# A change to a kernel

A Trainium2 kernel in raw Bass. Each change is traced through the code before it is run; then its result is given, and at the end why.

## The inputs

From the reference program:

~~~python
D_MODEL = 1024
BATCH = 1
SEQ = 1024
DEPTH = 1
CHUNK = 64
HEAD_DIM = 64
A_Q_HEADS = 8
A_KV_HEADS = 2
A_GROUP = A_Q_HEADS // A_KV_HEADS
A_WINDOW = 128
A_BAND = A_WINDOW // CHUNK
B_HEADS = 8
B_LEFT_CHUNKS = 8
B_BAND = B_LEFT_CHUNKS + 1
B_REL_CLIP = 256
T5_BUCKETS = 32
T5_MAX_DIST = 128
D_FF = 4 * D_MODEL
EPS = 1e-6
SCALE = HEAD_DIM ** -0.5
NEG = -1e30
A_Q_W = A_Q_HEADS * HEAD_DIM
A_KV_W = A_KV_HEADS * HEAD_DIM
B_W = B_HEADS * HEAD_DIM
MIX_W = A_Q_W + B_W
IN_W = A_Q_W + 2 * A_KV_W + 3 * B_W
kernel_name = "hybrid_swa_sink_chunked_relbias_block"
_drawn_inputs = setup_inputs
def setup_inputs(seed: int = 0) -> dict:
    key = jax.random.key(seed)
    ks = jax.random.split(key, 14)
    f32 = jnp.float32
    nrm = lambda k, shp, sc: jax.random.normal(k, shp, f32) * sc
    return {
        "x": nrm(ks[0], (BATCH, SEQ, D_MODEL), 1.0),
        "w_in": nrm(ks[1], (DEPTH, D_MODEL, IN_W), D_MODEL ** -0.5),
        "b_in": nrm(ks[2], (DEPTH, IN_W), 0.02),
        "w_out": nrm(ks[3], (DEPTH, MIX_W, D_MODEL), MIX_W ** -0.5),
        "sinks": nrm(ks[4], (DEPTH, A_Q_HEADS), 0.5),
        "t5_bias": nrm(ks[5], (T5_BUCKETS, A_Q_HEADS), 0.2),
        "rel_table": nrm(ks[6], (DEPTH, 2 * B_REL_CLIP + 1, B_HEADS), 0.2),
        "g_pre_mix": 1.0 + nrm(ks[7], (DEPTH, D_MODEL), 0.05),
        "g_post_mix": 1.0 + nrm(ks[8], (DEPTH, D_MODEL), 0.05),
        "g_pre_mlp": 1.0 + nrm(ks[9], (DEPTH, D_MODEL), 0.05),
        "g_post_mlp": 1.0 + nrm(ks[10], (DEPTH, D_MODEL), 0.05),
        "w_up": nrm(ks[11], (DEPTH, D_MODEL, D_FF), D_MODEL ** -0.5),
        "w_down": nrm(ks[12], (DEPTH, D_FF, D_MODEL), D_FF ** -0.5),
    }
def setup_inputs(seed=0):
    import zlib
    import numpy as np
    out = dict(_drawn_inputs(seed))
    spreads = {}
    factors = {'sinks': 8.0}
    for name, (base, spread) in spreads.items():
        noise = np.random.default_rng([zlib.crc32(name.encode()), seed]).standard_normal(out[name].shape)
        drawn = base * np.exp(spread * noise) if base else spread * noise
        out[name] = __import__('jax').numpy.asarray(drawn.astype(out[name].dtype))
    for name, factor in factors.items():
        out[name] = (out[name] * factor).astype(out[name].dtype)
    return out
~~~

## The kernel

This version passes the check below. Parts that the changes do not touch are left out, as marked.

~~~python
import math
from contextlib import ExitStack
import numpy as np
import concourse.bass as bass
from concourse import mybir
P = 128
D = 1024
SEQ = 1024
T = SEQ // P
KT = D // P
HD = 64
FF = 4 * D
# ... lines 13 to 16 left out
NPROJ = 18
AK, AV, BV, BQ, BK = 4, 5, 6, 10, 14
FC = 256
NCH = FF // FC
# ... lines 21 to 35 left out
def build(nc, x, w_in, b_in, w_out, sinks, t5, rel, g_pre_mix, g_post_mix, g_pre_mlp, g_post_mlp,
# ... lines 37 to 39 left out
    def sb(name, kb, shape, dt=F32):
        return nc.alloc_sbuf_tensor_at(name, shape, dt, offset=base + int(kb * 1024))
    def sem(name):
        return ctx.enter_context(nc.semaphore(name))
    with ctx:
        win_raw = sb("win_raw", 0, [P, 2, KT, P])
        win_hi = sb("win_hi", 8, [P, 2, KT, P], F32R)
        win_lo = sb("win_lo", 16, [P, 2, KT, P], F32R)
        x_all = sb("x_all", 24, [P, T, D])
# ... lines 49 to 54 stand in the diff
        arow = sb("arow", 179, [8, LA])
        wo_hi = sb("wo_hi", 0, [P, KT, D], F32R)
        wo_lo = sb("wo_lo", 32, [P, KT, D], F32R)
        qst = sb("qst", 96, [P, 2, 2, SEQ])
        vst = sb("vst", 112, [P, 2, T, P])
        bias_a = sb("bias_a", 123, [P, 2, 2, A_KEYS * P])
# ... lines 61 to 67 left out
        wo_raw = sb("wo_raw", 200, [P, D])
        h2_hi = sb("h2_hi", 64, [P, KT, SEQ], F32R)
        h2_lo = sb("h2_lo", 96, [P, KT, SEQ], F32R)
        xr = sb("xr", 128, [P, 2, D])
        hs = sb("hs", 136, [P, 2, D])
        mixr_hi = sb("mixr_hi", 144, [P, 2, KT, P], F32R)
        mixr_lo = sb("mixr_lo", 152, [P, 2, KT, P], F32R)
        up_raw = sb("up_raw", 160, [P, KT, FC])
        gy = sb("gy", 200, [P, D])
        y = sb("y", 0, [P, T, D])
        up_hi = sb("up_hi", 32, [P, KT, FC], F32R)
        up_lo = sb("up_lo", 40, [P, KT, FC], F32R)
        up1_hi = sb("up1_hi", 0, [P, KT, FC], F32R)
# ... lines 81 to 86 stand in the diff
        relu = sb("relu", 176, [P, 2, 512])
        usq = sb("usq", 180, [P, 2, 512])
        dn_raw = sb("dn_raw", 184, [P, 2, D])
        gf = sb("gf", 192, [P, D])
        ident = sb("ident", 206.5, [P, P])
        small = sb("small", 207, [P, 160])
        bcol = small[:, 0:18]
        g1 = small[:, 18:26]
        g2 = small[:, 26:34]
        sink = small[:, 34:42]
        ss1, std1, var1, ya1, rs1 = (small[:, 42 + 8 * n:50 + 8 * n] for n in range(5))
        nmax = small[:, 82:84]
        rsum = small[:, 86:88]
        rinv = small[:, 90:92]
        ss2, std2, var2, ya2, rs2 = (small[:, 92 + 4 * n:96 + 4 * n] for n in range(5))
# ... lines 102 to 108 stand in the diff
        def score_bank(n, group_a):
# ... lines 110 to 115 stand in the diff
        a_rep = nc.dram_tensor("bias_a_rep", (8, P, LA), F32).ap()
        b_rep = nc.dram_tensor("bias_b_rep", (8, P, LB), F32).ap()
        x1_dram = nc.dram_tensor("x1_rows", (SEQ, D), F32).ap()
        s_const = sem("const_landed")
        s_x = [sem(f"x_landed{n}") for n in range(T)]
        s_tab = sem("tables_landed")
        s_rows = sem("bias_rows_ready")
        s_rowst = sem("bias_rows_stored")
        s_rep = sem("bias_rows_replicated")
        s_id = sem("ident_ready")
        s_sink = sem("sink_ready")
# ... lines 127 to 133 stand in the diff
        s_g1 = sem("g1_landed")
        s_xn = sem("xn_ready")
        s_t1 = sem("x_transposed")
        s_h1hi = sem("h1_hi_ready")
        s_h1lo = sem("h1_lo_ready")
        s_win = [sem(f"win_landed{n}") for n in range(2)]
        s_winhi = sem("win_hi_ready")
        s_winlo = sem("win_lo_ready")
        s_proj = sem("proj_done")
        s_pev = sem("proj_stored")
# ... lines 144 to 164 left out
        s_gy = sem("gy_landed")
# ... lines 166 to 184 left out
        s_dnhi = sem("dn_hi_ready")
        s_dnlo = sem("dn_lo_ready")
        s_ub = sem("up_bank_done")
# ... lines 188 to 191 left out
        s_d = sem("down_tile_done")
        s_yadd = sem("y_added")
        s_gf = sem("gf_landed")
        s_xf = [sem(f"xf_landed{n}") for n in range(2)]
        s_ssf = sem("sumsq3_ready")
        s_stdf = sem("std3_ready")
# ... lines 198 to 203 stand in the diff
            nc.vector.reciprocal(ya, std).then_inc(chain, 1)
            dve.wait_ge(chain, done + 2)
            nc.vector.tensor_tensor(rs, ya, ya, ALU.mult).then_inc(chain, 1)
            dve.wait_ge(chain, done + 3)
            nc.vector.tensor_tensor(rs, rs, var, ALU.mult).then_inc(chain, 1)
            dve.wait_ge(chain, done + 4)
            nc.vector.tensor_scalar(rs, rs, -0.5, 1.5, ALU.mult, ALU.add).then_inc(chain, 1)
            dve.wait_ge(chain, done + 5)
            nc.vector.tensor_tensor(rs, rs, ya, ALU.mult).then_inc(chain, 1)
        STEP = 6
        block = ctx.enter_context(nc.Block())
        @block.sync
        def _(sp):
            def load_x(g):
                for t in (2 * g, 2 * g + 1):
                    sp.dma_start(x_all[:, t], x[t * P:(t + 1) * P, :]).then_inc(s_x[t], 16)
            load_x(0)
            sp.dma_start(g1, g_pre_mix).then_inc(s_g1, 16)
            sp.dma_start(win_raw[:, 0], w_in[0]).then_inc(s_win[0], 16)
            load_x(1)
            load_x(2)
            sp.dma_start(win_raw[:, 1], w_in[1]).then_inc(s_win[1], 16)
            load_x(3)
            sp.dma_start(relrow[:, 0:513], rel).then_inc(s_tab, 16)
            sp.dma_start(t5row[:], t5).then_inc(s_tab, 16)
# ... lines 229 to 241 stand in the diff
                    sp.wait_ge(s_winlo, 2 * i + s + 1)
                    sp.dma_start(win_raw[:, s], w_in[bass.ds(j, 1)].rearrange("a p k n -> (a p) k n")
                                 ).then_inc(s_win[s], 16)
            def stage_scores(p):
                s = p % 2
                for hh in range(2):
# ... lines 248 to 256 left out
            def stage_values(p):
                s, kv = p % 2, p // 2
                if p < 4:
                    for hh in range(2):
                        sp.dma_start(vst[:, s, :, 64 * hh:64 * hh + 64],
                                     v_tok[:, 0, :, 64 * kv:64 * kv + 64]).then_inc(s_vst[s], 16)
                else:
# ... lines 264 to 270 stand in the diff
            sp.wait_ge(s_vd, 5)
            stage_values(0)
            stage_values(1)
            sp.dma_start(wo_raw[:], w_out[0:P, :]).then_inc(s_wo, 16)
            for p in range(8):
                if p >= 4:
                    for n in range(2 * (p - 4) + 1, 2 * (p - 4) + 3):
# ... lines 278 to 280 left out
                        else:
                            sp.dma_start(up_raw[:], w_up[0]).then_inc(s_up, 16)
                            sp.dma_start(gy[:], bass.AP(g_post_mix.tensor, 0, [[0, P], [1, D]])).then_inc(s_gy, 16)
# ... lines 284 to 290 left out
            with sp.Fori(0, T // 2 - 1) as i:
# ... lines 292 to 299 left out
            sp.dma_start(dn_raw[:], w_down[0]).then_inc(s_dn, 16)
            sp.dma_start(gf[:], bass.AP(g_post_mlp.tensor, 0, [[0, P], [1, D]])).then_inc(s_gf, 16)
# ... lines 302 to 305 left out
            def load_dn(c):
                sp.wait_ge(s_dnhi, c)
                sp.wait_ge(s_dnlo, c)
                sp.dma_start(dn_raw[:], w_down[bass.ds(c, 1)].rearrange("a p k n -> (a p) k n")
# ... lines 310 to 317 left out
            with sp.Fori(2, NCH) as c:
                nxt = sp.snap(c)
                load_up(nxt)
                load_dn(nxt)
            for t in range(T):
                if t >= 2:
                    sp.wait_ge(s_o, t - 1)
                sp.dma_start(xf[:, t % 2], x1_dram[t * P:(t + 1) * P, :]).then_inc(s_xf[t % 2], 16)
# ... lines 326 to 332 stand in the diff
        def _(pool):
            nc.gpsimd.memset(ident[:], 0.0).then_inc(s_id, 1)
            pool.wait_ge(s_id, 1)
            nc.gpsimd.affine_select(out=ident[:], in_=ident[:], compare_op=ALU.not_equal, fill=1.0, base=0,
                                    pattern=[[-1, P]], channel_multiplier=1).then_inc(s_id, 1)
            pool.wait_ge(s_tab, 32)
            for lo, hi, b in t5_runs():
                last = nc.gpsimd.tensor_scalar(arow[:, lo:hi], t5row[:, b:b + 1].to_broadcast([8, hi - lo]),
                                               -1.0, None, ALU.mult)
            last.then_inc(s_rows, 1)
# ... lines 343 to 346 left out
            pool.wait_ge(s_proj, NPROJ)
            for p in range(8):
# ... lines 349 to 355 left out
                    nc.gpsimd.memset(qst[64:128, s, 0], 0.0).then_inc(s_zero, 1)
                pool.wait_ge(s_bl[s], 32 * (p // 2 + 1))
                if p < 4:
                    nc.gpsimd.memset(bias_a[0:64, s, :, 0:64], -NEG)
                    nc.gpsimd.memset(bias_a[0:64, s, :, 192:256], -NEG)
                    nc.gpsimd.memset(bias_a[64:128, s, :, 0:128], -NEG).then_inc(s_bm, 1)
# ... lines 362 to 368 stand in the diff
                nc.gpsimd.tensor_tensor(y[:, t], y[:, t], xf[:, s], ALU.add).then_inc(s_o, 1)
        @block.scalar
# ... lines 371 to 405 stand in the diff
            with act.Fori(0, NPROJ // 2 - 1) as i:
                for s in range(2):
                    act.wait_ge(s_proj, 2 * i + s + 1)
                    nc.scalar.activation(qkv[:, 2 * i + s, :], two(4 + 2 * s), ACT.Identity,
                                         bias=bcol[:, bass.ds(2 * i + s, 1)],
                                         scale=scol[:, bass.ds(2 * i + s, 1)]).then_inc(s_pev, 1)
                    win_hi_tile(s, 16 * i + 32)
            for j in range(NPROJ - 2, NPROJ):
# ... lines 414 to 419 stand in the diff
                                     ACT.Copy).then_inc(s_va, 1)
            def attention(base, group_a, first_pair):
                w = A_KEYS if group_a else B_KEYS
                def exp(n):
                    t, hh = (n % UNITS) // 2, n % 2
                    c0 = (w - min(t + 1, w)) * P
                    act.wait_ge(s_nm, base + n + 1)
                    if group_a:
                        src, dst = score_a[:, n % 4, c0:], prob_a[:, n % 4, c0:]
                    else:
                        src = dst = prob_b[:, n % 3, c0:]
                    nc.scalar.activation(dst, src, ACT.Exp, bias=nmax[:, hh:hh + 1], scale=-1.0,
                                         accum_out=rsum[:, hh:hh + 1]).then_inc(s_exp, 1)
                def store_mix(n):
                    t, hh, pair = (n % UNITS) // 2, n % 2, n // UNITS
                    if hh == 1 and t % 4 == 3:
                        g = t // 4
                        act.wait_ge(s_pv, base + n + 1)
                        nc.scalar.activation(
                            mix[:, first_pair + pair + (0 if group_a else 4), g * 512:g * 512 + 512],
                            ps[:, 6 + g, :], ACT.Copy).then_inc(s_mix, 1)
                exp(0)
                for n in range(2 * UNITS):
# ... lines 443 to 447 left out
                    if group_a:
                        nc.scalar.activation(probT[:, n % 4, 0:nk * P], ps[:, 4 + n % 2, 0:nk * P], ACT.Copy
                                             ).then_inc(s_pta, 1)
                    else:
                        half = nk // 2 * P
                        nc.scalar.activation(probT[:, n % 4, half:nk * P], ps[:, 5, 0:nk * P - half], ACT.Copy
# ... lines 454 to 456 left out
                    if not group_a and hh == 0:
                        kt, q = 2 * (first_pair + pair) + t // 4, t % 4
                        cols = slice(q * 256, q * 256 + 256)
                        if q == 0:
                            act.wait_ge(s_wo, 16 * (kt + 1))
                        nc.scalar.activation(wo_hi[:, kt, cols], wo_raw[:, cols], ACT.Copy).then_inc(s_wohi, 1)
                store_mix(2 * UNITS - 1)
            with act.Fori(0, 2) as i:
                attention(2 * UNITS * i, True, 2 * i)
            with act.Fori(0, 2) as i:
                attention(4 * UNITS + 2 * UNITS * i, False, 2 * i)
            def mix_hi(t, s):
                nc.scalar.activation(mixr_hi[:, s], mix[:, :, bass.ts(t, P)], ACT.Copy).then_inc(s_mh, 1)
            def h2_hi_tile(t):
                act.wait_ge(s_t2, t + 1)
                nc.scalar.activation(h2_hi[:, :, bass.ts(t, P)], blocks(two(4)), ACT.Copy).then_inc(s_h2hi, 1)
            def out_norm(t, s, between, before_h):
                act.wait_ge(s_y, t + 1)
                nc.scalar.activation(two(6), two(2 * s), ACT.Square, accum_out=ss2[:, s:s + 1]).then_inc(s_ssq, 1)
                act.wait_ge(s_ssq, 2 * t + 1)
                nc.scalar.activation(std2[:, s:s + 1], ss2[:, s:s + 1], ACT.Sqrt, bias=epsc, scale=1.0 / D
# ... lines 478 to 480 left out
                nc.scalar.activation(two(6), xr[:, s], ACT.Square, accum_out=ss2[:, 2 + s:3 + s]).then_inc(s_ssq, 1)
                act.wait_ge(s_ssq, 2 * t + 2)
                nc.scalar.activation(std2[:, 2 + s:3 + s], ss2[:, 2 + s:3 + s], ACT.Sqrt, bias=epsc, scale=1.0 / D
                                     ).then_inc(s_std2, 1)
                before_h()
                act.wait_ge(s_ch2, STEP * (2 * t + 2))
                nc.scalar.activation(hs[:, s], xr[:, s], ACT.Copy, scale=rs2[:, 2 + s:3 + s]).then_inc(s_h, 1)
            def nothing():
                pass
            def up_hi_chunk(c, dst=up_hi):
                act.wait_ge(s_up, 16 * (c + 1))
                for k in range(KT):
                    last = nc.scalar.activation(dst[:, k], up_raw[:, k], ACT.Copy, scale=g2[:, k:k + 1])
                last.then_inc(s_uphi, 1)
# ... lines 495 to 500 left out
            with act.Fori(1, T // 2 - 1) as i:
# ... lines 502 to 506 left out
                    out_norm(t, s, other_tiles, nothing)
            def last_tiles():
                h2_hi_tile(T - 4)
                act.wait_ge(s_wofree, 1)
                up_hi_chunk(0)
# ... lines 512 to 520 stand in the diff
                    act.wait_ge(s_ub, 4 * c + b + 1)
                    nc.scalar.activation(relu[:, b % 2], ps[:, b, :], ACT.Relu).then_inc(s_relu, 1)
                    act.wait_ge(s_usq, 4 * c + b + 1)
                    nc.scalar.activation(u_hi[slot][:, ft, blk * 512:blk * 512 + 512], usq[:, b % 2], ACT.Copy
                                         ).then_inc(s_uhi, 1)
            u_hi_banks(0, 0, (0, 1))
            up_hi_chunk(1, up1_hi)
            u_hi_banks(0, 0, (2, 3))
            for s in range(2):
                act.wait_ge(s_x1st[s], 16 * (T // 2))
            def mlp_step(c, slot, last_up):
# ... lines 532 to 539 stand in the diff
            mlp_step(0, 1, False)
            with act.Fori(0, (NCH - 4) // 2) as i:
                for s in range(2):
# ... lines 543 to 549 stand in the diff
                                     accum_out=ss1[:, t:t + 1]).then_inc(s_ssf, 1)
                act.wait_ge(s_ssf, t + 1)
                nc.scalar.activation(std1[:, t:t + 1], ss1[:, t:t + 1], ACT.Sqrt, bias=epsc, scale=1.0 / D
                                     ).then_inc(s_stdf, 1)
        @block.vector
        def _(dve):
            nc.vector.memset(epsc, EPS).then_inc(s_ch1, 1)
            nc.vector.memset(scol, 1.0).then_inc(s_scol, 1)
            dve.wait_ge(s_scol, 1)
            nc.vector.memset(scol[:, 0:AK], -SCALE).then_inc(s_scol, 1)
            nc.vector.memset(scol[:, BQ:BK], -SCALE).then_inc(s_scol, 1)
            def win_lo_tile(s, ready):
                dve.wait_ge(s_winhi, ready)
                for k in range(KT):
                    last = nc.vector.scalar_tensor_tensor(
                        out=win_lo[:, s, k], in0=win_raw[:, s, k], scalar=g1[:, k:k + 1],
                        in1=win_hi[:, s, k].bitcast(F32), op0=ALU.mult, op1=ALU.subtract)
                last.then_inc(s_winlo, 1)
            def normalize_x(g):
                two_cols = slice(2 * g, 2 * g + 2)
                dve.wait_ge(s_std1, g + 1)
                rstd(dve, s_ch1, 1 + STEP * g, ss1[:, two_cols], std1[:, two_cols], var1[:, two_cols],
                     ya1[:, two_cols], rs1[:, two_cols])
                dve.wait_ge(s_ch1, 1 + STEP * (g + 1))
                for t in (2 * g, 2 * g + 1):
                    nc.vector.tensor_scalar(x_all[:, t], x_all[:, t], rs1[:, t:t + 1], None, ALU.mult
                                            ).then_inc(s_xn, 1)
            def h1_lo_tiles(g):
# ... lines 578 to 584 stand in the diff
            normalize_x(1)
            h1_lo_tiles(0)
            h1_lo_tiles(1)
            normalize_x(2)
            win_lo_tile(1, 2)
            normalize_x(3)
# ... lines 591 to 596 left out
            with dve.Fori(0, NPROJ // 2 - 1) as i:
                for s in range(2):
                    win_lo_tile(s, 2 * i + s + 3)
            for v in range(5):
                dve.wait_ge(s_vt, 2 * v + 2)
                nc.vector.tensor_copy(v_tok[:, v, 4:8, :].rearrange("p t d -> p (t d)"), ps[:, 2 * (v % 2) + 1, :]
                                      ).then_inc(s_vd, 1)
            def attention(base, group_a, first_pair):
                w = A_KEYS if group_a else B_KEYS
                def scores(n):
# ... lines 607 to 615 left out
                    nc.vector.memset(spare[:, n % 2:n % 2 + 1], 0.0)
                    nc.vector.tensor_tensor_reduce(
                        (score_a[:, n % 4] if group_a else prob_b[:, n % 3])[:, c0:c1],
                        score_bank(n, group_a)[:, 0:c1 - c0], (bias_a if group_a else bias_b)[:, pair, hh, c0:c1], 1.0,
                        pairsink[:, 2 * pair + hh:2 * pair + hh + 1] if group_a else 3.0e38, ALU.add, ALU.min,
# ... lines 621 to 631 left out
                def copy_transposed(n):
                    nk = min((n % UNITS) // 2 + 1, w)
                    half = nk // 2 * P
                    if nk > 1:
                        dve.wait_ge(s_pt, base + n + 1)
                        nc.vector.tensor_copy(probT[:, n % 4, 0:half], ps[:, 4, 0:half]).then_inc(s_ptd, 1)
                if group_a:
                    nc.vector.tensor_copy(pairsink[:], sink[:, bass.ds(2 * first_pair, 4)]).then_inc(s_psink, 1)
                    dve.wait_ge(s_psink, base_body[0] + 1)
                    nc.vector.memset(spare[:, 2:3], 0.0)
# ... lines 642 to 645 left out
                for n in range(2 * UNITS):
# ... lines 647 to 655 left out
                    if not group_a and hh == 0:
                        kt, q = 2 * (first_pair + pair) + t // 4, t % 4
                        cols = slice(q * 256, q * 256 + 256)
                        dve.wait_ge(s_wohi, 4 * kt + q + 1)
                        last = nc.vector.tensor_tensor(wo_lo[:, kt, cols], wo_raw[:, cols],
                                                       wo_hi[:, kt, cols].bitcast(F32), ALU.subtract)
                        if q == 3:
                            last.then_inc(s_wolo, 1)
            base_body = [0]
            dve.wait_ge(s_sink, 1)
            with dve.Fori(0, 2) as i:
                base_body[0] = i
                attention(2 * UNITS * i, True, 2 * i)
            with dve.Fori(0, 2) as i:
                attention(4 * UNITS + 2 * UNITS * i, False, 2 * i)
            def mix_lo(t, s):
                dve.wait_ge(s_mh, t + 1)
                nc.vector.tensor_tensor(mixr_lo[:, s], mix[:, :, bass.ts(t, P)], mixr_hi[:, s].bitcast(F32),
                                        ALU.subtract).then_inc(s_ml, 1)
            def h2_lo_tile(t):
                dve.wait_ge(s_h2hi, t + 1)
                cols = bass.ts(t, P)
                nc.vector.tensor_tensor(h2_lo[:, :, cols], blocks(two(4)), h2_hi[:, :, cols].bitcast(F32),
                                        ALU.subtract).then_inc(s_h2lo, 1)
            def out_norm(t, s, landed, between, before_rstd):
                one, two_ = slice(s, s + 1), slice(2 + s, 3 + s)
                dve.wait_ge(s_std2, 2 * t + 1)
                rstd(dve, s_ch2, 2 * STEP * t, ss2[:, one], std2[:, one], var2[:, one], ya2[:, one], rs2[:, one])
                dve.wait_ge(s_ch2, 2 * STEP * t + STEP)
                if not isinstance(t, int) or t >= 2:
                    dve.wait_ge(s_t2, t - 1)
                nc.vector.scalar_tensor_tensor(out=hs[:, s], in0=two(2 * s), scalar=rs2[:, one], in1=gy[:],
# ... lines 688 to 691 left out
                nc.vector.tensor_tensor(xr[:, s], xr[:, s], hs[:, s], ALU.add).then_inc(s_x1, 1)
                before_rstd()
                dve.wait_ge(s_std2, 2 * t + 2)
                rstd(dve, s_ch2, 2 * STEP * t + STEP, ss2[:, two_], std2[:, two_], var2[:, two_], ya2[:, two_],
                     rs2[:, two_])
            def nothing():
                pass
            def up_lo_k(k, c=0, hi=up_hi, lo=up_lo):
                if k == 0:
                    dve.wait_ge(s_uphi, c + 1)
                last = nc.vector.scalar_tensor_tensor(
                    out=lo[:, k], in0=up_raw[:, k], scalar=g2[:, k:k + 1], in1=hi[:, k].bitcast(F32),
# ... lines 704 to 716 stand in the diff
                for s in range(2):
                    t = 2 * i + s
                    out_norm(t, s, 16 * (i + 1), lambda: mix_lo(t + 2, s), lambda: h2_lo_tile(t - 2))
            def last_tiles():
                h2_lo_tile(T - 4)
                for k in range(KT):
# ... lines 723 to 727 left out
            def u_banks(c, slot, banks=range(4), first=False):
                for b in banks:
                    blk, ft, r = b // 2, b % 2, b % 2
                    cols = slice(blk * 512, blk * 512 + 512)
                    dve.wait_ge(s_relu, 4 * c + b + 1)
                    nc.vector.tensor_tensor(usq[:, r], relu[:, r], relu[:, r], ALU.mult).then_inc(s_usq, 1)
# ... lines 734 to 740 stand in the diff
                    if first:
# ... lines 742 to 747 stand in the diff
            u_banks(0, 0, (0, 1))
            for k in range(KT):
                up_lo_k(k, 1, up1_hi, up1_lo)
            u_banks(0, 0, (2, 3))
            for s in range(2):
                dve.wait_ge(s_x1st[s], 16 * (T // 2))
            dn_lo_chunk(0)
            u_banks(1, 1)
            y_tiles(0, True, True)
            with dve.Fori(0, (NCH - 4) // 2) as i:
                for s in range(2):
                    c = 2 * i + 1 + s
                    dn_lo_chunk(c)
                    u_banks(c + 1, s)
                    y_tiles(c, False, True)
# ... lines 763 to 784 stand in the diff
                pe.matmul(out, w_hi_, x_hi_, start=start, stop=False)
                pe.matmul(out, w_hi_, x_lo_, start=False, stop=False)
                return pe.matmul(out, w_lo_, x_hi_, start=False, stop=stop)
# ... lines 788 to 798 stand in the diff
                cols = slice(blk * 512, blk * 512 + 512)
                for k in ks:
                    last = three(ps[:, 4 + 2 * s + blk, :], win_hi[:, s, k], win_lo[:, s, k],
                                 h1_hi[:, k, cols], h1_lo[:, k, cols], k == 0, k == KT - 1)
                return last
            pe.wait_ge(s_id, 2)
            x_transposes(0)
            x_transposes(1)
            pe.wait_ge(s_winhi, 1)
            pe.wait_ge(s_winlo, 1)
            pe.wait_ge(s_h1hi, T // 2)
            pe.wait_ge(s_h1lo, T // 2)
            project(0, 0, range(KT // 2))
            x_transposes(2)
            project(0, 0, range(KT // 2, KT))
# ... lines 814 to 820 stand in the diff
            for s in range(2):
                project(s, 1).then_inc(s_proj, 1)
            with pe.Fori(1, NPROJ // 2) as i:
                for s in range(2):
                    pe.wait_ge(s_winhi, 2 * i + s + 1)
# ... lines 826 to 832 stand in the diff
                        pe.wait_ge((s_va, s_vd)[half], v - 1)
                    for q in range(4):
                        t = 4 * half + q
                        last = pe.transpose(ps[:, 2 * (v % 2) + half, q * P:(q + 1) * P], qkv[:, AV + v, t * P:(t + 1) * P],
                                            ident[:])
# ... lines 838 to 843 stand in the diff
                def scores(n):
                    t, hh, pair = (n % UNITS) // 2, n % 2, n // UNITS
                    nk = min(t + 1, w)
                    if n % UNITS == 0:
                        pe.wait_ge(s_stage[pair], landed)
                        pe.wait_ge(s_zero, first_pair + pair + (1 if group_a else 5))
                    if n >= ahead:
                        pe.wait_ge(s_nm, base + n - ahead + 1)
                    first = (t + 1 - nk) * P
                    for c in range(0, nk * P, 512):
                        c1 = min(c + 512, nk * P)
                        keys = slice(first + c, first + c1)
                        last = pe.matmul(score_bank(n, group_a)[:, c:c1], qst[:, pair, hh, t * P:(t + 1) * P],
                                         qkv[:, AK, keys] if group_a else
                                         qkv[:, bass.ds(BK + first_pair + pair, 1), keys].rearrange("p a n -> p (a n)"),
                                         start=True, stop=True)
                    last.then_inc(s_qk, 1)
                def transposes(n):
# ... lines 862 to 864 left out
                    for k in range(nk):
# ... lines 866 to 869 left out
                        last = pe.transpose(ps[:, bank, at * P:(at + 1) * P],
                                            prob_of(n, group_a)[:, c0 + k * P:c0 + (k + 1) * P], ident[:])
                    last.then_inc(s_pt, 1)
                def weigh(m):
# ... lines 874 to 877 left out
                    for k in range(nk):
                        key = t + 1 - nk + k
                        for hh in range(2):
                            last = pe.matmul(ps[64 * hh:64 * hh + 64, 6 + t // 4, (t % 4) * P:(t % 4) * P + P],
# ... lines 882 to 884 left out
                    last.then_inc(s_pv, 2)
# ... lines 886 to 909 left out
            with pe.Fori(0, 2) as i:
                attention(2 * UNITS * i, 0, True, 2 * i, 32 * i + 32, 32 * i + 32)
            with pe.Fori(0, 2) as i:
                attention(4 * UNITS + 2 * UNITS * i, per_body * i, False, 2 * i,
                          64 + 32 * i + 32, 64 + 16 * i + 16)
            def out_tile(t, s, low_first=False):
                pe.wait_ge(s_mh, t + 1)
                pe.wait_ge(s_ml, t + 1)
                if low_first:
                    for blk in range(2):
                        for k in range(KT):
                            last = pe.matmul(ps[:, 2 * s + blk, :], mixr_hi[:, s, k],
                                             wo_lo[:, k, blk * 512:blk * 512 + 512], start=(k == 0), stop=False)
                    last.then_inc(s_wofree, 1)
                    for blk in range(2):
                        for k in range(KT):
                            cols = slice(blk * 512, blk * 512 + 512)
                            pe.matmul(ps[:, 2 * s + blk, :], mixr_hi[:, s, k], wo_hi[:, k, cols],
                                      start=False, stop=False)
                            last = pe.matmul(ps[:, 2 * s + blk, :], mixr_lo[:, s, k], wo_hi[:, k, cols],
                                             start=False, stop=(k == KT - 1))
                else:
                    for blk in range(2):
                        cols = slice(blk * 512, blk * 512 + 512)
                        for k in range(KT):
                            last = three(ps[:, 2 * s + blk, :], mixr_hi[:, s, k], mixr_lo[:, s, k],
                                         wo_hi[:, k, cols], wo_lo[:, k, cols], k == 0, k == KT - 1)
                last.then_inc(s_y, 1)
            def h_transposes(t, s):
                pe.wait_ge(s_h, t + 1)
                if not isinstance(t, int) or t > 0:
                    pe.wait_ge(s_h2hi, t)
                    pe.wait_ge(s_h2lo, t)
                for k in range(KT):
                    last = pe.transpose(two(4)[:, k * P:(k + 1) * P], hs[:, s, k * P:(k + 1) * P], ident[:])
                last.then_inc(s_t2, 1)
# ... lines 946 to 952 left out
            with pe.Fori(2, T // 2 - 1) as i:
                out_tile(2 * i, 0)
                h_transposes(2 * i - 2, 0)
                out_tile(2 * i + 1, 1)
                h_transposes(2 * i - 1, 1)
            out_tile(T - 2, 0)
# ... lines 959 to 983 stand in the diff
                        pe.wait_ge(s_ulo, 4 * c + (2 if t == 0 else 4))
                    for blk in range(2):
                        cols = slice(blk * 512, blk * 512 + 512)
# ... lines 987 to 1001 stand in the diff
            up_bank(0, 2, up_hi, up_lo)
            up_bank(0, 3, up_hi, up_lo)
            up(1, up1_hi, up1_lo)
            down(0, 0)
            with pe.Fori(0, (NCH - 4) // 2) as i:
                for s in range(2):
# ... lines 1008 to 1017 stand in the diff
    import concourse.bacc as _bacc
    from concourse import mybir as _mybir
    from concourse.bass_utils import run_bass_kernel_spmd as _run
    order = list(range(0, 6)) + list(range(14, 18)) + list(range(6, 14))
    def tiles(w, rows, cols):
        k, n = w.shape
        return w.reshape(k // rows, rows, n // cols, cols).transpose(2, 1, 0, 3)
    a = _np.asarray
    arrays = {
        "x": a(x)[0],
        "w_in": tiles(a(w_in)[0], P, P)[order],
        "b_in": a(b_in)[0].reshape(NPROJ, P)[order].T,
# ... lines 1030 to 1038 left out
        "w_down": a(w_down)[0].reshape(NCH, 2, P, D).transpose(0, 2, 1, 3),
# ... lines 1040 to 1046 left out
    out = nc.dram_tensor("out_x", (SEQ, D), _mybir.dt.from_np(_np.dtype("float32")), kind="ExternalOutput").ap()
    build(nc, out=out, **args)
    r = _run(nc, [feed], core_ids=[0])
    return r.results[0]["out_x"].reshape(1, SEQ, D)
~~~

## The check

Each version is built for the chip and then run in the instruction-level simulator with its race detector on. The run must end, and the outputs must be finite and agree with the reference within bounds. A version can fail by a data race, a semaphore race, a deadlock, NaN or inf, wrong values, a read of memory that it has not written, or a refusal by the build. The simulator fills memory that was never written with NaN and refuses most reads of bytes that still belong to an earlier tile.

## Change 1, to the kernel above

~~~diff
--- before.py
+++ after.py
@@ -49,6 +49,7 @@
         qkv = sb("qkv", 24, [P, NPROJ, SEQ])
         h1_hi = sb("h1_hi", 96, [P, KT, SEQ], F32R)
         h1_lo = sb("h1_lo", 128, [P, KT, SEQ], F32R)
+        squares = sb("squares", 164, [P, D])
         relrow = sb("relrow", 172, [8, 520])
         brow = sb("brow", 175, [8, LB])
         t5row = sb("t5row", 178, [8, 32])
@@ -81,6 +82,8 @@
         up1_lo = sb("up1_lo", 8, [P, KT, FC], F32R)
         dn_hi = sb("dn_hi", 48, [P, 2, D], F32R)
         dn_lo = sb("dn_lo", 56, [P, 2, D], F32R)
+        dl_hi = sb("dl_hi", 32, [P, 2, D], F32R)
+        dl_lo = sb("dl_lo", 40, [P, 2, D], F32R)
         u_hi = [sb(f"u_hi{s}", 144 - 16 * s, [P, 2, SEQ], F32R) for s in range(2)]
         u_lo = [sb(f"u_lo{s}", 152 - 16 * s, [P, 2, SEQ], F32R) for s in range(2)]
         xf = sb("xf", 168, [P, 2, D])
@@ -102,7 +105,7 @@
         epsc = small[:, 114:115]
         scol = small[:, 116:134]
         pairsink = small[:, 134:138]
-        spare = small[:, 138:141]
+        spare = small[:, 138:142]
         ps = ctx.enter_context(nc.psum_tensor("ps", [P, 8, 512], F32))
         def two(b):
             return ps[:, b:b + 2, :].rearrange("p b n -> p (b n)")
@@ -110,6 +113,7 @@
             return ps[:, n % 4, :] if group_a else two(2 * (n % 2))
         def prob_of(n, group_a):
             return prob_a[:, n % 4] if group_a else prob_b[:, n % 3]
+        xbank = (0, 2, 4, 6, 0, 2, 0, 2)
         def blocks(ap):
             return ap.rearrange("p (k n) -> p k n", n=P)
         bdram = nc.dram_tensor("bias_rows", (8, LA + LB), F32).ap()
@@ -127,7 +131,7 @@
         s_scol = sem("scol_ready")
         s_bcol = sem("bcol_ready")
         s_psink = sem("pair_sinks_ready")
-        s_warm = sem("sqrt_table_in")
+        s_warm = sem("table_in")
         s_ss1 = sem("sumsq1_ready")
         s_std1 = sem("std1_ready")
         s_ch1 = sem("rstd1_step")
@@ -198,6 +202,7 @@
         s_chf = sem("rstd3_step")
         s_of = sem("out_scaled")
         s_o = sem("out_ready")
+        s_olast = sem("last_out_ready")
         s_out = sem("out_stored")
         def rstd(dve, chain, done, ss, std, var, ya, rs):
             nc.vector.tensor_scalar(var, ss, 1.0 / D, EPS, ALU.mult, ALU.add).then_inc(chain, 1)
@@ -229,13 +234,17 @@
             sp.dma_start(bcol, b_in).then_inc(s_const, 16)
             sp.dma_start(g2, g_pre_mlp).then_inc(s_const, 16)
             sp.dma_start(sink, bass.AP(sinks.tensor, 0, [[0, P], [1, 8]])).then_inc(s_const, 16)
+            for s in range(2):
+                sp.wait_ge(s_winhi, s + 1)
+                sp.wait_ge(s_winlo, s + 1)
+                sp.dma_start(win_raw[:, s], w_in[2 + s]).then_inc(s_win[s], 16)
             sp.wait_ge(s_rows, 2)
             sp.dma_start(bdram[:, 0:LA], arow[:]).then_inc(s_rowst, 16)
             sp.dma_start(bdram[:, LA:LA + LB], brow[:]).then_inc(s_rowst, 16)
             sp.wait_ge(s_rowst, 32)
             sp.dma_start(a_rep, bass.AP(bdram.tensor, 0, [[LA + LB, 8], [0, P], [1, LA]])).then_inc(s_rep, 16)
             sp.dma_start(b_rep, bass.AP(bdram.tensor, LA, [[LA + LB, 8], [0, P], [1, LB]])).then_inc(s_rep, 16)
-            with sp.Fori(0, NPROJ // 2 - 1) as i:
+            with sp.Fori(1, NPROJ // 2 - 1) as i:
                 for s in range(2):
                     j = sp.snap(2 * i + 2 + s)
                     sp.wait_ge(s_winhi, 2 * i + s + 1)
@@ -264,7 +273,7 @@
                     sp.dma_start(vst[:, s], v_tok[:, 1 + p - 4]).then_inc(s_vst[s], 16)
             sp.wait_ge(s_rep, 32)
             sp.wait_ge(s_proj, NPROJ)
-            sp.wait_ge(s_pev, NPROJ)
+            sp.wait_ge(s_pev, AK)
             stage_scores(0)
             stage_scores(1)
             sp.wait_ge(s_va, 5)
@@ -326,7 +335,10 @@
                 if t >= 2:
                     sp.dma_start(out[(t - 2) * P:(t - 1) * P, :], y[:, t - 2]).then_inc(s_out, 16)
             for t in (T - 2, T - 1):
-                sp.wait_ge(s_o, t + 1)
+                if t < T - 1:
+                    sp.wait_ge(s_o, t + 1)
+                else:
+                    sp.wait_ge(s_olast, 1)
                 sp.dma_start(out[t * P:(t + 1) * P, :], y[:, t]).then_inc(s_out, 16)
             sp.wait_ge(s_out, 16 * T)
         @block.gpsimd
@@ -362,7 +374,7 @@
                 else:
                     nc.gpsimd.memset(bias_b[0:64, s, :, 576:640], -NEG)
                     nc.gpsimd.memset(bias_b[64:128, s, :, 0:64], -NEG).then_inc(s_bm, 1)
-            for t in range(T):
+            for t in range(T - 1):
                 s = t % 2
                 pool.wait_ge(s_of, t + 1)
                 pool.wait_ge(s_xf[s], 16 * (t // 2 + 1))
@@ -371,35 +383,43 @@
         def _(act):
             act.wait_ge(s_ch1, 1)
             nc.scalar.activation(spare[:, 2:3], epsc, ACT.Sqrt).then_inc(s_warm, 1)
-            def sums_of_squares(g):
-                for t in (2 * g, 2 * g + 1):
-                    act.wait_ge(s_x[t], 16)
-                    if t:
-                        act.wait_ge(s_ss1, t)
-                    nc.scalar.activation(two(6), x_all[:, t], ACT.Square, accum_out=ss1[:, t:t + 1]
-                                         ).then_inc(s_ss1, 1)
+            def square(t):
+                act.wait_ge(s_x[t], 16)
+                if t:
+                    act.wait_ge(s_ss1, t)
+                nc.scalar.activation(squares[:], x_all[:, t], ACT.Square, accum_out=ss1[:, t:t + 1]
+                                     ).then_inc(s_ss1, 1)
+            def root(g):
                 act.wait_ge(s_ss1, 2 * g + 2)
                 nc.scalar.activation(std1[:, 2 * g:2 * g + 2], ss1[:, 2 * g:2 * g + 2], ACT.Sqrt, bias=epsc,
                                      scale=1.0 / D).then_inc(s_std1, 1)
             def h1_hi_tiles(g):
                 for t in (2 * g, 2 * g + 1):
                     act.wait_ge(s_t1, t + 1)
-                    nc.scalar.activation(h1_hi[:, :, t * P:(t + 1) * P], blocks(two(2 * (t % 2))), ACT.Copy
+                    nc.scalar.activation(h1_hi[:, :, t * P:(t + 1) * P], blocks(two(xbank[t])), ACT.Copy
                                          ).then_inc(s_h1hi, 1)
             def win_hi_tile(s, landed):
                 act.wait_ge(s_win[s], landed)
                 for k in range(KT):
                     last = nc.scalar.activation(win_hi[:, s, k], win_raw[:, s, k], ACT.Copy, scale=g1[:, k:k + 1])
                 last.then_inc(s_winhi, 1)
-            sums_of_squares(0)
+            square(0)
+            square(1)
+            root(0)
             act.wait_ge(s_g1, 16)
             win_hi_tile(0, 16)
-            sums_of_squares(1)
+            square(2)
+            square(3)
+            root(1)
             h1_hi_tiles(0)
-            sums_of_squares(2)
+            square(4)
             h1_hi_tiles(1)
+            square(5)
+            root(2)
+            square(6)
+            square(7)
+            root(3)
             win_hi_tile(1, 16)
-            sums_of_squares(3)
             h1_hi_tiles(2)
             h1_hi_tiles(3)
             act.wait_ge(s_bcol, 1)
@@ -414,6 +434,7 @@
                 act.wait_ge(s_proj, j + 1)
                 nc.scalar.activation(qkv[:, j, :], two(4 + 2 * (j % 2)), ACT.Identity,
                                      bias=bcol[:, j:j + 1], scale=scol[:, j:j + 1]).then_inc(s_pev, 1)
+            nc.scalar.activation(spare[:, 3:4], epsc, ACT.Exp).then_inc(s_warm, 1)
             for v in range(5):
                 act.wait_ge(s_vt, 2 * v + 1)
                 nc.scalar.activation(v_tok[:, v, 0:4, :].rearrange("p t d -> p (t d)"), ps[:, 2 * (v % 2), :],
@@ -512,9 +533,9 @@
             out_norm(T - 2, 0, last_tiles, nothing)
             out_norm(T - 1, 1, lambda: h2_hi_tile(T - 3), lambda: h2_hi_tile(T - 2))
             h2_hi_tile(T - 1)
-            def dn_hi_chunk(c):
+            def dn_hi_chunk(c, dst=dn_hi):
                 act.wait_ge(s_dn, 16 * (c + 1))
-                nc.scalar.activation(dn_hi[:], dn_raw[:], ACT.Copy).then_inc(s_dnhi, 1)
+                nc.scalar.activation(dst[:], dn_raw[:], ACT.Copy).then_inc(s_dnhi, 1)
             def u_hi_banks(c, slot, banks=range(4)):
                 for b in banks:
                     blk, ft = b // 2, b % 2
@@ -532,8 +553,7 @@
                 if not isinstance(c, int) or c > 0:
                     act.wait_ge(s_d, T * c)
                 dn_hi_chunk(c)
-                if slot is not None:
-                    u_hi_banks(c + 1, slot)
+                u_hi_banks(c + 1, slot)
                 if not last_up:
                     act.wait_ge(s_ub, 4 * (c + 2))
                     up_hi_chunk(c + 2)
@@ -543,7 +563,8 @@
                     mlp_step(2 * i + 1 + s, s, False)
             mlp_step(NCH - 3, 0, False)
             mlp_step(NCH - 2, 1, True)
-            mlp_step(NCH - 1, None, True)
+            act.wait_ge(s_ub, 4 * NCH)
+            dn_hi_chunk(NCH - 1, dl_hi)
             for t in range(T):
                 act.wait_ge(s_yadd, T * (NCH - 1) + t + 1)
                 nc.scalar.activation(two(0), y[:, t], ACT.Square,
@@ -578,7 +599,7 @@
                 for t in (2 * g, 2 * g + 1):
                     dve.wait_ge(s_h1hi, t + 1)
                     cols = slice(t * P, (t + 1) * P)
-                    nc.vector.tensor_tensor(h1_lo[:, :, cols], blocks(two(2 * (t % 2))),
+                    nc.vector.tensor_tensor(h1_lo[:, :, cols], blocks(two(xbank[t])),
                                             h1_hi[:, :, cols].bitcast(F32), ALU.subtract).then_inc(s_h1lo, 1)
             normalize_x(0)
             win_lo_tile(0, 1)
@@ -704,13 +725,13 @@
                     op0=ALU.mult, op1=ALU.subtract)
                 if k == KT - 1:
                     last.then_inc(s_uplo, 1)
-            def dn_lo_chunk(c):
+            def dn_lo_chunk(c, hi=dn_hi, lo=dn_lo):
                 dve.wait_ge(s_dnhi, c + 1)
-                nc.vector.tensor_tensor(dn_lo[:], dn_raw[:], dn_hi[:].bitcast(F32), ALU.subtract
+                nc.vector.tensor_tensor(lo[:], dn_raw[:], hi[:].bitcast(F32), ALU.subtract
                                         ).then_inc(s_dnlo, 1)
-            dve.wait_ge(s_gy, 16)
             mix_lo(0, 0)
             mix_lo(1, 1)
+            dve.wait_ge(s_gy, 16)
             for t in range(2):
                 out_norm(t, t, 16, lambda: mix_lo(t + 2, t), nothing)
             with dve.Fori(1, T // 2 - 1) as i:
@@ -734,7 +755,7 @@
                     dve.wait_ge(s_uhi, 4 * c + b + 1)
                     nc.vector.tensor_tensor(u_lo[slot][:, ft, cols], usq[:, r], u_hi[slot][:, ft, cols].bitcast(F32),
                                             ALU.subtract).then_inc(s_ulo, 1)
-            def y_tiles(c, first, prefetch):
+            def y_tiles(c, first, prefetch, last_dn=False):
                 for t in range(T):
                     dve.wait_ge(s_d, T * c + t + 1)
                     src = two(4 + 2 * (t % 2))
@@ -742,6 +763,8 @@
                         nc.vector.tensor_copy(y[:, t], src).then_inc(s_yadd, 1)
                     else:
                         nc.vector.tensor_tensor(y[:, t], src, y[:, t], ALU.add).then_inc(s_yadd, 1)
+                    if last_dn and t == 2:
+                        dn_lo_chunk(NCH - 1, dl_hi, dl_lo)
                     if prefetch and 2 <= t < 2 + KT // 2:
                         up_lo_k(2 * t - 4, c + 2)
                         up_lo_k(2 * t - 3, c + 2)
@@ -763,22 +786,32 @@
             for c in (NCH - 3, NCH - 2):
                 dn_lo_chunk(c)
                 u_banks(c + 1, (c + 1) % 2)
-                y_tiles(c, False, c + 2 < NCH)
-            dn_lo_chunk(NCH - 1)
+                y_tiles(c, False, c + 2 < NCH, last_dn=(c == NCH - 2))
             dve.wait_ge(s_gf, 16)
-            def finish(t):
-                one = slice(t, t + 1)
-                dve.wait_ge(s_stdf, t + 1)
-                rstd(dve, s_chf, STEP * t, ss1[:, one], std1[:, one], var1[:, one], ya1[:, one], rs1[:, one])
-                dve.wait_ge(s_chf, STEP * t + STEP)
-                nc.vector.scalar_tensor_tensor(out=y[:, t], in0=y[:, t], scalar=rs1[:, one], in1=gf[:],
+            def add_last(t):
+                dve.wait_ge(s_d, T * (NCH - 1) + t + 1)
+                nc.vector.tensor_tensor(y[:, t], two(4 + 2 * (t % 2)), y[:, t], ALU.add).then_inc(s_yadd, 1)
+            def roots(g):
+                cols = slice(2 * g, 2 * g + 2)
+                dve.wait_ge(s_stdf, 2 * g + 2)
+                rstd(dve, s_chf, STEP * g, ss1[:, cols], std1[:, cols], var1[:, cols], ya1[:, cols], rs1[:, cols])
+            def scale(t):
+                dve.wait_ge(s_chf, STEP * (t // 2 + 1))
+                nc.vector.scalar_tensor_tensor(out=y[:, t], in0=y[:, t], scalar=rs1[:, t:t + 1], in1=gf[:],
                                                op0=ALU.mult, op1=ALU.mult).then_inc(s_of, 1)
             for t in range(T):
-                dve.wait_ge(s_d, T * (NCH - 1) + t + 1)
-                nc.vector.tensor_tensor(y[:, t], two(4 + 2 * (t % 2)), y[:, t], ALU.add).then_inc(s_yadd, 1)
-                if t >= 1:
-                    finish(t - 1)
-            finish(T - 1)
+                add_last(t)
+                if t >= 3 and t % 2 == 1:
+                    scale(t - 2)
+                if t >= 2 and t % 2 == 0:
+                    roots(t // 2 - 1)
+                    scale(t - 2)
+            roots(T // 2 - 1)
+            scale(T - 2)
+            scale(T - 1)
+            dve.wait_ge(s_of, T)
+            dve.wait_ge(s_xf[1], 16 * (T // 2))
+            nc.vector.tensor_tensor(y[:, T - 1], y[:, T - 1], xf[:, 1], ALU.add).then_inc(s_olast, 1)
         @block.tensor
         def _(pe):
             def three(out, w_hi_, w_lo_, x_hi_, x_lo_, start, stop):
@@ -788,11 +821,12 @@
             def x_transposes(g):
                 for t in (2 * g, 2 * g + 1):
                     pe.wait_ge(s_xn, t + 1)
-                    if t >= 2:
-                        pe.wait_ge(s_h1hi, t - 1)
-                        pe.wait_ge(s_h1lo, t - 1)
+                    if t >= 4:
+                        former = max(u for u in range(t) if xbank[u] == xbank[t])
+                        pe.wait_ge(s_h1hi, former + 1)
+                        pe.wait_ge(s_h1lo, former + 1)
                     for k in range(KT):
-                        last = pe.transpose(ps[:, 2 * (t % 2) + k // 4, (k % 4) * P:(k % 4) * P + P],
+                        last = pe.transpose(ps[:, xbank[t] + k // 4, (k % 4) * P:(k % 4) * P + P],
                                             x_all[:, t, k * P:(k + 1) * P], ident[:])
                     last.then_inc(s_t1, 1)
             def project(s, blk, ks=range(KT)):
@@ -814,7 +848,6 @@
             x_transposes(3)
             pe.wait_ge(s_winhi, 2)
             pe.wait_ge(s_winlo, 2)
-            pe.wait_ge(s_std1, T // 2)
             project(1, 0)
             pe.wait_ge(s_h1hi, T)
             pe.wait_ge(s_h1lo, T)
@@ -826,7 +859,7 @@
                     pe.wait_ge(s_winlo, 2 * i + s + 1)
                     project(s, 0)
                     project(s, 1).then_inc(s_proj, 1)
-            pe.wait_ge(s_pev, NPROJ)
+            pe.wait_ge(s_pev, AV + 5)
             for v in range(5):
                 for half in range(2):
                     if v >= 2:
@@ -838,6 +871,7 @@
                     last.then_inc(s_vt, 1)
             pe.wait_ge(s_va, 5)
             pe.wait_ge(s_vd, 5)
+            pe.wait_ge(s_pev, NPROJ)
             def attention(base, copies, group_a, first_pair, landed, values_landed):
                 w = A_KEYS if group_a else B_KEYS
                 ahead = 4 if group_a else 2
@@ -959,25 +993,26 @@
             h_transposes(T - 4, 0)
             out_tile(T - 1, 1, low_first=True)
             h_transposes(T - 3, 1)
-            def up_bank(c, b, hi, lo):
+            def up_bank(c, b, hi, lo, ks=range(KT)):
                 blk, ft = b // 2, b % 2
                 cols = slice(blk * 512, blk * 512 + 512)
                 fc = slice(ft * P, ft * P + P)
-                for k in range(KT):
+                for k in ks:
                     last = three(ps[:, b, :], hi[:, k, fc], lo[:, k, fc],
                                  h2_hi[:, k, cols], h2_lo[:, k, cols], k == 0, k == KT - 1)
-                last.then_inc(s_ub, 1)
+                if ks[-1] == KT - 1:
+                    last.then_inc(s_ub, 1)
             def up(c, hi=up_hi, lo=up_lo):
                 pe.wait_ge(s_uphi, c + 1)
                 pe.wait_ge(s_uplo, c + 1)
                 for b in range(4):
                     pe.wait_ge(s_relu, 4 * (c - 1) + b + 1)
                     up_bank(c, b, hi, lo)
-            def down(c, slot):
+            def down(c, slot, hi=dn_hi, lo=dn_lo):
                 pe.wait_ge(s_dnhi, c + 1)
                 pe.wait_ge(s_dnlo, c + 1)
                 for t in range(T):
-                    if t >= 2:
+                    if t >= 2 or not isinstance(c, int) or c > 0:
                         pe.wait_ge(s_yadd, T * c + t - 1)
                     if t % (T // 2) == 0:
                         pe.wait_ge(s_uhi, 4 * c + (2 if t == 0 else 4))
@@ -987,15 +1022,16 @@
                         for k in range(2):
                             tok = slice(t * P, (t + 1) * P)
                             last = three(ps[:, 4 + 2 * (t % 2) + blk, :], u_hi[slot][:, k, tok], u_lo[slot][:, k, tok],
-                                         dn_hi[:, k, cols], dn_lo[:, k, cols], k == 0, k == 1)
+                                         hi[:, k, cols], lo[:, k, cols], k == 0, k == 1)
                     last.then_inc(s_d, 1)
             pe.wait_ge(s_uphi, 1)
             pe.wait_ge(s_uplo, 1)
             pe.wait_ge(s_yn, T - 1)
             pe.wait_ge(s_h2lo, T // 2)
             up_bank(0, 0, up_hi, up_lo)
+            up_bank(0, 1, up_hi, up_lo, range(KT // 2))
             h_transposes(T - 2, 0)
-            up_bank(0, 1, up_hi, up_lo)
+            up_bank(0, 1, up_hi, up_lo, range(KT // 2, KT))
             h_transposes(T - 1, 1)
             pe.wait_ge(s_h2hi, T)
             pe.wait_ge(s_h2lo, T)
@@ -1008,10 +1044,10 @@
                     c = 2 * i + 1 + s
                     up(c + 1)
                     down(c, (1 + s) % 2)
-            for c in range(2 * ((NCH - 4) // 2) + 1, NCH):
-                if c + 1 < NCH:
-                    up(c + 1)
+            for c in range(2 * ((NCH - 4) // 2) + 1, NCH - 1):
+                up(c + 1)
                 down(c, c % 2)
+            down(NCH - 1, (NCH - 1) % 2, dl_hi, dl_lo)
 def kernel(x, w_in, b_in, w_out, sinks, t5_bias, rel_table, g_pre_mix, g_post_mix, g_pre_mlp, g_post_mlp,
            w_up, w_down):
     import numpy as _np
~~~

### Trace

1. The hunks, in order.
- `squares` added at 164 KiB, 4 KiB.
- `dl_hi`, `dl_lo` added at 32 and 40 KiB, 8 KiB each.
- `spare` widened to columns 138:142.
- `xbank` chooses PSUM pairs for the x transposes.
- `s_warm` renamed; `s_olast` added.
- SP: the first two window reloads are hoisted and the loop starts at 1; the staging wait falls from `NPROJ` to `AK`; the last store waits `s_olast`.
- Pool: final loop is `T - 1`.
- ACT: squares go to SBUF and are reordered; a dummy Exp is added; `dn_hi_chunk` gets `dst`; the last MLP step is replaced.
- DVE: `xbank`, `s_gy` wait moved, `dn_lo_chunk` for chunk 15 hoisted, tail done in pairs.
- PE: transpose waits, `s_std1` wait dropped, `s_pev` waits split, `up_bank(0, 1)` split, `down` given operands and more waits.

2. Space. `squares` spans 164 to 168 KiB; `h1_lo` ends at 160 and `relrow` starts at 172. `up_raw` (160 to 168) is first loaded in the late pair loop. Lines 61 to 67 are left out; the buffers they would hold belong to attention, which follows `s_proj`. Projection needs `s_h1hi` 8, hence every square done. `dl_hi` covers `up_hi` and `dl_lo` covers `up_lo`; `y` ends at 32 and `dn_hi` starts at 48. `small` has 160 columns, and no printed name uses column 141.

3. Square order on ACT. `square(t)` waits `s_ss1` at t, so each overwrite of `squares` follows the former's completion, and `root(g)` waits `2 * g + 2`. Could the order block? `h1_hi_tiles(0)` needs `s_t1` 2, thus `s_xn` 2, thus `s_std1` 1, given by `root(0)`. `h1_hi_tiles(1)` needs `s_std1` 2, given by `root(1)`. `normalize_x(2)` needs 3, and `root(2)` needs only `square(5)`. `win_lo_tile(1, 2)` needs `win_hi_tile(1)`, which precedes `h1_hi_tiles(2)`. No cycle.

4. `xbank` by hand. Tiles 0 to 3 use banks 0-1, 2-3, 4-5, 6-7, all unused before, because the squares no longer write `two(6)`. Tile 4 (bank 0) has former 0 and waits 1; tile 5 has former 1 and waits 2; tile 6 has former 4 and waits 5; tile 7 has former 5 and waits 6. Both `s_h1hi` and `s_h1lo` are waited. Does `project(0, 0)` into bank 4 meet tile 2's readers? It waits `s_h1hi` and `s_h1lo` at 4, so both engines have finished banks 4 to 7. The interleaved transposes use banks 0 to 3, so bank 4's open accumulation keeps its written bits: the Trainium skill's PSUM page limits the clearing to the bank written. The dropped `s_std1` wait guarded only the old scratch.

5. Window reload. Old trip i=0 loaded `w_in[2 + s]` after `s_winhi` and `s_winlo` at s+1; the hoisted lines are identical, and `Fori(1, 8)` begins at j=4 with waits 3. The last trip, i=7, s=1, gives j=17. The hoisted waits now precede `s_rows`; do they depend on it? Of the loads, `win_hi_tile(0)` and `(1)` need only x, g1 and windows, all issued before; the identity, which the transposes ahead of `win_hi_tile(1)` need, is written on Pool before `s_rows`. `s_win[s]` had reached 16 before its second increment, since `s_winhi` follows that wait.

6. Staging at `s_pev` 4. `stage_scores` is partly left out. The data it can want for pairs 0 and 1 of group A are query tiles among 0 to 3, which count 4 covers. `s_proj` 18 is still waited, so the `h1_hi` bytes under `qst` are dead. Later pairs read tiles 10 and up; their visible ordering comes through attention on PE, which waits `s_pev` at `NPROJ` before it starts. Keys in `qkv[:, AK]` and from `BK` are read by PE after that wait too.

7. Value transposes at `s_pev` 10. They read tiles 5 to 9, and 10 increments cover tiles 0 to 9. They write banks 0 to 3, while tiles 16 and 17 may still be leaving banks 4 to 7. Banks 0 to 3 were last read for `s_h1hi` and `s_h1lo` at 8, waited before the second projections. Attention writes begin after `s_pev` 18, `s_va` 5 and `s_vd` 5.

8. Dummy Exp. It reads `epsc`, ready at `s_ch1` 1, and writes only column 141. Its `s_warm` increment has no printed wait.

9. `s_gy` moved. `mix_lo` reads `mix` and `mixr_hi`, not `gy`; the first use of `gy` is in `out_norm`, after the wait.

10. Split `up_bank(0, 1)`. The halves are k 0..3 and 4..7; start is set at k=0, stop and `s_ub` at k=7. The transposes between write `two(4)`, not bank 1. Bank 1 last held output tile 6, and `s_yn` at 7 precedes. Columns 0:512 of h2 are ready by `s_h2lo` 4.

11. The last down chunk. NCH is 16. ACT's step 14 waits `s_d` 112, converts chunk 14, then runs `u_hi_banks(15, 1)`. Next it waits `s_ub` 64 and writes `dl_hi` over `up_hi`. Does anything still read `up_hi` or `up_lo`? PE's `up(15)` is complete at 64, and it had waited `s_uplo` 16, so DVE's reads are complete. DVE writes `dl_lo` after `s_dnhi` 16, which follows that `s_ub` wait.

12. Can that DVE wait block? It stands after tile 2 of `y_tiles(14)`. ACT needs `s_usq` 64, issued by `u_banks(15)` before `y_tiles(14)`; `s_ub` 64, from `up(15)` ahead of `down(14)` on PE; and `s_dn` 256, from SP after `s_dnhi` and `s_dnlo` at 15, both from chunk 14. All lie behind. PE may pause in `down(14)` at tile 4 for `s_yadd` 115, but nothing of the chain needs `down(14)`.

13. Early readiness of chunk 15 removes the old hidden order between `down(15)` and the banks' readers. Is it replaced? With c=15, t=0 waits 119 (tile 6 of chunk 14) and t=1 waits 120 (tile 7). These are exactly the former readers of banks 4-5 and 6-7. Loop trips have a non-integer c and take the same wait; c=0 keeps the old form. The PE loop over 13 and 14 does `up(14)`, `down(13)`, `up(15)`, `down(14)`, then the `dl` call uses slot 1, as `u_banks(15)` wrote.

14. DVE tail. t=2: add 2, roots(0), scale 0. t=3: add 3, scale 1. t=4: roots(1), scale 2. t=5: scale 3. t=6: roots(2), scale 4. t=7: scale 5. Then roots(3), scales 6 and 7. `roots(g)` needs `s_stdf` 2g+2, whose adds are already issued. `rstd` makes six increments, and `scale(t)` waits 6(t//2+1). Squares on ACT have read `y` before scaling, because `s_stdf` follows `s_ssf`. Their scratch banks 0 and 1 are free after `s_ub` 64.

15. Last tile. Pool handles t 0..6, so `s_o` ends at 7; SP's load of `xf` 7 wants 6, the store of tile 6 wants 7. DVE waits `s_of` 8 and `s_xf[1]` 64 (loads 1, 3, 5, 7), then adds and increments `s_olast`. Tile 7 has no Pool writer left.

16. Weighing. No printed line leaves a fault. The riskiest new access is the write of `dl_hi` and `dl_lo` over the up weights, closed by `act.wait_ge(s_ub, 4 * NCH)`; next is bank reuse in `down(15)`, closed by the widened `s_yadd` wait. The residual doubt is the left-out staging code behind `s_pev` 4. The forecast is a pass.

Verdict before the run: it passes the check (chance of passing: 90 in 100).

### Result

The version passed the check.

## Why change 1 passed

A near version failed with a data race:

~~~text
PsumBankConflict: PSUM bank conflict (core 0): DVE READ(ps) and the earlier PE WRITE(ps) both use PSUM bank 4, partitions 0-31, and nothing orders them: the earlier instruction is PE instruction #5278 and engine DVE is only synchronized with PE instructions through #5260.
Prior Instruction I-6442 :  PE Matmult out=[dt.float32@ps_set+2048:[[4096, 128], [1, 512]]] in=[dt.float32r@dl_hi_89_set+1024:[[2048, 128], [1, 512]], dt.float32r@u_lo1_94_set+1024:[[2048, 128], [1, 128]]] start_tensor_calc=False stop_tensor_calc=True tile_size=(128, 128) tile_position=(0, 0) 
[cut]
~~~

From that version to this one:

~~~diff
--- before.py
+++ after.py
@@ -1013,5 +1013,5 @@
                 pe.wait_ge(s_dnlo, c + 1)
                 for t in range(T):
-                    if t >= 2:
+                    if t >= 2 or not isinstance(c, int) or c > 0:
                         pe.wait_ge(s_yadd, T * c + t - 1)
                     if t % (T // 2) == 0:
~~~

It holds because `down` now orders its first two tiles itself. Chunk 15's low weights moved from after `y_tiles(14)` to `if last_dn and t == 2`. So `s_dnlo` reaching 16 no longer implies that DVE has read tiles 6 and 7 of chunk 14 out of banks 4-5 and 6-7. The line that keeps it right is `if t >= 2 or not isinstance(c, int) or c > 0:`. With c=15 it makes t=0 wait `s_yadd` 119 and t=1 wait 120.

The near version differs only there: `if t >= 2:`. Its message names PE writing `ps_set+2048`, the start of bank 4, from `dl_hi` and `u_lo1` at +1024. That is `down(15)`, t=0, blk 0, k=1, the last matmul of `three`. The DVE read is not identified; likely it is `y_tiles(14)` adding tile 6 from `two(4)`, since DVE is synchronized only through PE #5260 and the write is #5278.

The rule, two engines unordered on one bank, comes from the message. The Trainium skill's PSUM page agrees: such a pair raises `PSUM_COLLISION` on the chip when its accesses to one bank and quadrant coincide (not run). By the code, a late read could also take chunk 15's sum.

The trace in hindsight. The forecast was right. Step 13 decided it: it saw that early chunk 15 weights remove the old order, and recounted 119 and 120 are right. Step 16 ranked this second, behind the `dl_hi` overlay.

Step 12 is false in "at tile 4 for `s_yadd` 115": when DVE stops after tile 2, `s_yadd` is already 112 + 3 = 115, so tile 4 proceeds; tile 5 is held, for 116. The no-deadlock conclusion stands.

Step 6 is false in "Later pairs read tiles 10 and up": `if p < 4` leaves pairs 2 and 3 in group A, likely on query tiles 2 and 3, within count 4. That step rests on left-out staging lines; the pass settles its doubt for the simulator only.

Step 2 is too broad in "Projection needs `s_h1hi` 8": `project(0, 0)` starts at `T // 2`, which is 4, and the blk 1 matmuls, which raise `s_proj`, wait for 8. Its conclusion stands, since it rests on `s_proj`.

To carry over. When a weight-preparation step is hoisted ahead of the last reads of a PSUM bank, check whether its semaphore was the only thing ordering the next matmul's first tiles behind those reads, and compute the replacement wait for t=0 and t=1.
